# Two modulated layers: gated attention hybrid, bidirectional state-space mixer, feed-forward blocks

A Trainium2 kernel in Tile, and a series of changes to it. Each change is traced through the code, then its result is given.

The kernel keeps `x` as 16 tiles of [128, 256] in SBUF and runs a hybrid attention stage, a state-space stage and feed-forward stages over it. Weights come in as `raw` tiles on the sync queue, and `next_half` turns all but those of `w_st` into high and low halves that `cut` hands to the matmuls. Modulation columns come from `ada` tiles, which `ada_sum` multiplies by the broadcast row `cond` on the Vector engine, while part of one gate is summed on the PE from `condT`. Pools with fixed slot counts (`wp`, `ev`, `pso`, `ps1`, `psm` and stage pools) hold the temporaries, and a tile's first write waits until the earlier tile in its slot has been read. The waits between engines are generated from the tiles' reads and writes.

## The inputs

The reference program's inputs, by name, type and shape:

~~~text
x: float32 [1, 256, 2048]
c: float32 [1, 2048]
positions: int32 [1, 256]
ada_w: float32 [2, 2048, 12288]
ada_b: float32 [2, 12288]
norm_mix_g: float32 [2, 2048]
norm_ffn_g: float32 [2, 2048]
ffn_w1: float32 [2, 2048, 8192]
ffn_w2: float32 [2, 8192, 2048]
hyb_w_in: float32 [1, 2048, 3136]
sgu_norm_g: float32 [1, 1024]
sgu_w: float32 [1, 8, 128, 128]
sgu_b: float32 [1, 8, 128]
mla_q_norm_g: float32 [1, 512]
mla_kv_norm_g: float32 [1, 512]
mla_w_uq: float32 [1, 512, 1536]
mla_w_ukv: float32 [1, 512, 2048]
hyb_w_out: float32 [1, 2048, 2048]
ssm_w_in: float32 [1, 2048, 10368]
ssm_conv_w: float32 [1, 5, 6144]
ssm_conv_b: float32 [1, 6144]
ssm_dt_bias: float32 [1, 2, 64]
ssm_a_log: float32 [1, 2, 64]
ssm_d: float32 [1, 64]
ssm_norm_g: float32 [1, 4096]
ssm_w_out: float32 [1, 4096, 2048]
final_norm_g: float32 [2048]
~~~

## The kernel

This version passes the check below. Parts that the changes do not touch are left out, as marked.

~~~python
import math
from contextlib import ExitStack
import concourse.bass as bass
import concourse.tile as tile
from concourse import mybir
from concourse._compat import with_exitstack
F32 = mybir.dt.float32
F32R = mybir.dt.float32r
I32 = mybir.dt.int32
AF = mybir.ActivationFunctionType
ALU = mybir.AluOpType
AX = mybir.AxisListType
P = 128
S = 256
D = 2048
HALF = D // 2
KT = D // P
EPS = 1e-6
HEADS = 8
SCALE = (128 + 64) ** -0.5
GELU_C = math.sqrt(2.0 / math.pi)
PC = {}
# ... lines 23 to 30 left out
NPRM = _o
CC = {"ident": (0, 128), "rot": (128, 256), "invf": (256, 257), "tf": (257, 769), "tb": (769, 1281)}
NCST = 1281
SH1, SC1, G1, SH2, SC2, G2 = range(6)
ON_PE = (0, G1)
BY_TILE = ((0, SC1), (0, SH1), *((l, j) for l in range(2) for j in (SC2, SH2, G2)))
# ... lines 37 to 56 left out
):
    nc = tc.nc
    keep = ctx.enter_context(tc.tile_pool(name="keep", bufs=1))
    acts = {"A": ctx.enter_context(tc.tile_pool(name="actA", bufs=16))}
    wp = ctx.enter_context(tc.tile_pool(name="wp", bufs=3))
    ev = ctx.enter_context(tc.tile_pool(name="ev", bufs=9))
    pso = ctx.enter_context(tc.tile_pool(name="pso", bufs=4, space=bass.MemoryType.PSUM))
    ps1 = ctx.enter_context(tc.tile_pool(name="ps1", bufs=1, space=bass.MemoryType.PSUM))
    psm = ctx.enter_context(tc.tile_pool(name="psm", bufs=3, space=bass.MemoryType.PSUM))
    dram = ctx.enter_context(tc.tile_pool(name="dram", bufs=1, space=bass.MemoryType.DRAM))
    def sc(dt=F32):
        return ev.tile([P, S], dt, name="s")
    def bank():
        return psm.tile([P, 2 * S], F32, name="m")
    def pair():
        return acts["B"].tile([P, 2, S], F32, name="B")
    def flat(a):
        return a.rearrange("p a t -> p (a t)")
    cT = keep.tile([P, KT], F32, name="cT")
    nc.sync.dma_start(cT, cT_d)
    cst = keep.tile([P, 257], F32, name="cst")
    nc.sync.dma_start(cst, cst_d[:, :257])
    ident = cst[:, 0:128]
    rot = cst[:, 128:256]
    invf = cst[:, 256:257]
    x = keep.tile([P, KT, S], F32, name="x")
    for i in range(4):
        nc.sync.dma_start(x[:, 4 * i:4 * i + 4, :], xT[:, 4 * i:4 * i + 4, :])
    prm = keep.tile([P, NPRM], F32, name="prm")
    nc.sync.dma_start(prm, prm_d)
    for l, j in BY_TILE:
        if j in (SC1, SC2):
            v = prm[:, PC["adab"][0] + (l * 6 + j) * KT:PC["adab"][0] + (l * 6 + j + 1) * KT]
            nc.vector.tensor_scalar(v, v, 1.0, None, op0=ALU.add)
    def pr(name, i=None, n=1):
        a, b = PC[name]
        return prm[:, a:b] if i is None else prm[:, a + i:a + i + n]
    avg = {}
    for n in (D, 512):
        avg[n] = keep.tile([P, P], F32, name=f"avg{n}")
        nc.vector.memset(avg[n], 1.0 / n)
    epsc = keep.tile([P, 2], F32, name="epsc")
    nc.vector.memset(epsc[:, 0:1], EPS)
    nc.vector.memset(epsc[:, 1:2], 4.0 * EPS)
    eps1 = epsc[:, 0:1]
    nc.scalar.activation(condT := keep.tile([P, KT], F32, name="condT"), cT, AF.Tanh, scale=0.5)
    nc.vector.scalar_tensor_tensor(condT, condT, 1.0, cT, op0=ALU.add, op1=ALU.mult)
    nc.vector.tensor_scalar(condT, condT, 0.5, None, op0=ALU.mult)
    def spread_cond(pool):
        cond = pool.tile([P, D], F32, name="cond")
        nc.gpsimd.dma_start(cond, cr_d[0].partition_broadcast(P))
        for i in range(4):
            v = cond[:, i * 512:(i + 1) * 512]
            pc = bank()
            nc.scalar.activation(pc, v, AF.Tanh, scale=0.5)
            nc.vector.scalar_tensor_tensor(v, pc, 1.0, v, op0=ALU.add, op1=ALU.mult)
        return cond
    stream = {"src": [], "next": 0, "cur": [], "halves": [], "used": 0, "look": 2}
    for a in (w_hyb, *((w_f1[0, :32], w_f2[0, :32], w_f1[0, 32:], w_f2[0, 32:])), w_ssm, w_so,
              *((w_f1[1, :32], w_f2[1, :32], w_f1[1, 32:], w_f2[1, 32:]))):
        stream["src"] += [a[i] for i in range(a.shape[0])]
    rings = {"raw": [0], "whi": [0], "wlo": [0]}
    def more(*pools):
        for name, r in rings.items():
            r[1:] = [(wp, 3)] + [(pool, n[name]) for pool, n in pools if n.get(name)]
        stream["look"] = sum(n for _, n in rings["whi"][1:]) - 1
    def slot(name, width, dt=F32):
        i, pools = rings[name][0], rings[name][1:]
        rings[name][0] += 1
        i %= sum(n for _, n in pools)
        for pool, n in pools:
            if i < n:
                return pool.tile([P, width], dt, name=name, bufs=n)
            i -= n
    more()
    def load(src):
        raw = slot("raw", D)
        nc.sync.dma_start(raw, src)
        return raw
    def next_half():
# ... lines 137 to 147 left out
        if not st["cur"]:
            ada_units()
    def chunk():
        stream["used"] += 1
        return 2 * stream["used"] - 2
    def cut(w, a, n):
        st = stream
        i = w + a // HALF
        while len(st["halves"]) <= i + st["look"] and (st["cur"] or st["next"] < len(st["src"])):
            next_half()
        hi, lo = st["halves"][i]
        a %= HALF
        return hi[:, a:a + n], lo[:, a:a + n]
    def mm(o, w, s, act, first, last, clear=True):
        if o.shape[-1] == S:
            hi, lo = cut(w, s * P, P)
            for n, (a, b) in enumerate(((hi, 0), (hi, 1), (lo, 0))):
                nc.tensor.matmul(
                    o, a, act[:, b, :], start=clear and first and n == 0, stop=last and n == 2,
                    skip_group_check=True,
                )
            return
        mm_hi(o, w, s, act, first)
        mm_lo(o, w, s, act, last)
    def mm_hi(o, w, s, act, first):
        nc.tensor.matmul(o, cut(w, s * P, P)[0], flat(act), start=first, stop=False, skip_group_check=True)
    def mm_lo(o, w, s, act, last):
        nc.tensor.matmul(
            o[:, :S], cut(w, s * P, P)[1], act[:, 0, :], start=False, stop=last, skip_group_check=True
        )
    def acc_tile():
        return pso.tile([P, 2 * S], F32, name="o")
    def spare_bank():
        return ps1.tile([P, 2 * S], F32, name="p1")
    def gemm(hl, single=False):
        o = acc_tile()
        if single:
            o = o[:, :S]
        n = len(hl)
        for k in range(n):
            if k % KT == 0:
                w = chunk()
            if single:
                mm(o, w, k % KT, hl[k], k == 0, k == n - 1)
            elif k % 8 == 0:
                for i in range(k, k + 8):
                    mm_hi(o, w, i % KT, hl[i], i == 0)
                for i in range(k, k + 8):
                    mm_lo(o, w, i % KT, hl[i], i == n - 1)
        return o
    def gemm4(hl, n=None, spare=True, feed=None, hook=None, single=False):
        os = [spare_bank() if spare and m == 0 else acc_tile() for m in range(4)]
        if single:
            os = [o[:, :S] for o in os]
        n = n or len(hl)
        for k in range(n):
            if feed is not None:
                feed(k)
            if k % 4 == 0:
                w = chunk()
            if single:
                for m in range(4):
                    mm(os[m], w, (k % 4) * 4 + m, hl[k], k == 0, k == n - 1)
            elif k % 2:
                for i in (k - 1, k):
                    for m in range(4):
                        mm_hi(os[m], w, (i % 4) * 4 + m, hl[i], i == 0)
                for i in (k - 1, k):
                    for m in range(4):
                        mm_lo(os[m], w, (i % 4) * 4 + m, hl[i], i == n - 1)
            if hook is not None:
                hook(k)
        return os
    def gemm16(hl, feed):
        banks = [spare_bank()] + [acc_tile() for _ in range(4)] + [bank() for _ in range(3)]
        os = [b[:, i * S:(i + 1) * S] for b in banks for i in range(2)]
        for k in range(KT):
            feed(k)
            w = chunk()
            for m in range(16):
                mm(os[m], w, m, hl[k], k == 0, k == KT - 1, m % 2 == 0)
        return os
    def total(o, bias=None, scale=None, out=None):
        if o.shape[-1] == S:
            r = sc() if out is None else out
            if bias is not None:
                nc.scalar.activation(r, o, AF.Identity, bias=bias)
            elif scale is not None:
                nc.scalar.activation(r, o, AF.Copy, scale=scale)
            else:
                nc.scalar.copy(r, o)
            return r
        b = sc()
        if bias is not None:
            nc.scalar.activation(b, o[:, S:], AF.Identity, bias=bias)
        elif scale is not None:
            nc.scalar.activation(b, o[:, S:], AF.Copy, scale=scale)
        else:
            nc.scalar.copy(b, o[:, S:])
        r = sc() if out is None else out
        if scale is not None:
            nc.vector.scalar_tensor_tensor(r, o[:, :S], scale, b, op0=ALU.mult, op1=ALU.add)
        else:
            nc.vector.tensor_tensor(r, o[:, :S], b, op=ALU.add)
        return r
    def split_into(hl, a):
        nc.scalar.copy(hl[:, 0, :], a)
        nc.vector.tensor_tensor(hl[:, 1, :], a, hl[:, 0, :].bitcast(F32), op=ALU.subtract)
        return hl
    def split(a, tag, pool=None):
        return split_into((pool or acts[tag]).tile([P, 2, S], F32R, name=tag), a)
    mod = {(l, j): keep.tile([P, KT], F32, name=f"mod{l}{j}") for l in range(2) for j in range(6)}
    state = {"todo": [], "rate": 0.0, "due": 0.0, "cond": None, "row": None, "pin": 0, "hold": None}
    def ada_unit(l, j, t):
        m = mod[l, j]
        raw = load(ada[(l * 6 + j) * KT + t])
        if (l, j) == ON_PE and t < KT // 2:
            if t == 0:
                state["row"] = spare_bank()
            for i in range(4):
                nc.tensor.matmul(
                    state["row"][32 * i:32 * i + 1, :], condT[:, 2 * t + i // 2:2 * t + i // 2 + 1], raw[:, i * 512:(i + 1) * 512],
                    start=t == 0, stop=t == KT // 2 - 1, skip_group_check=True,
                )
            if t == KT // 2 - 1:
                rows = state["rows"]()
                nc.gpsimd.memset(rows, 0.0)
                for i in range(4):
                    nc.scalar.copy(flat(rows)[32 * i:32 * i + 1, :], state["row"][32 * i:32 * i + 1, :])
                pt = bank()
                for i in range(4):
                    nc.tensor.transpose(pt[:, i * P:(i + 1) * P], flat(rows)[:, i * P:(i + 1) * P], ident)
                v = m[:, 0:KT // 2].rearrange("p (r b) -> p b r", b=4)
                pv = pt.rearrange("p (b d r q) -> p b d r q", b=4, d=2, q=32)
                for d, other in enumerate((pr("adab", (l * 6 + j) * KT, KT // 2).rearrange("p (r b) -> p b r", b=4), v)):
                    nc.vector.tensor_tensor(v, pv[:, :, d, :, 0], other, op=ALU.add)
            return
        if state["hold"] is None:
            ada_sum(l, j, t, raw)
        else:
            state["hold"].append((l, j, t, raw))
    def ada_sum(l, j, t, raw):
        m = mod[l, j]
        ins = nc.vector.scalar_tensor_tensor(
            raw, raw, 0.5, state["cond"], op0=ALU.mult, op1=ALU.mult, accum_out=m[:, t:t + 1]
        )
        if state["pin"]:
            state["pin"] -= 1
            tc.keep_in_program_order(ins)
        if t == KT - 1 and (l, j) not in BY_TILE:
            t0 = KT // 2 if (l, j) == ON_PE else 0
            nc.vector.tensor_tensor(m[:, t0:], m[:, t0:], pr("adab", (l * 6 + j) * KT + t0, KT - t0), op=ALU.add)
    def ada_queue(js, over, skip=0):
        state["todo"] += js
        state["rate"] = len(state["todo"]) / over
        state["due"] = -skip * state["rate"]
    def ada_units():
        state["due"] += state["rate"]
        while state["due"] >= 1.0 and state["todo"]:
            state["due"] -= 1.0
            ada_unit(*state["todo"].pop(0))
    def ada_held():
        held, state["hold"] = state["hold"] or [], None
        for u in held:
            ada_sum(*u)
    def ada_flush():
        while state["todo"]:
            ada_unit(*state["todo"].pop(0))
    def units(*js):
        return [(l, j, t) for l, j in js for t in range(KT)]
    def gains(l, name, j):
        g = keep.tile([P, KT], F32, name=f"gs{l}{name}")
        nc.vector.scalar_tensor_tensor(g, mod[l, j], 1.0, pr(name), op0=ALU.add, op1=ALU.mult)
        return g
    def sumsq(a, acc, first):
        if first:
            nc.scalar.activation(acc, a, AF.Square)
            return
        sq = sc()
        nc.scalar.activation(sq, a, AF.Square)
        nc.vector.tensor_tensor(acc, acc, sq, op=ALU.add)
    def tables():
        tc.keep_in_program_order(nc.scalar.preload_act_table_set("natural_log_exp_and_others"))
# ... lines 331 to 340 left out
    def colmean(parts, n):
        ms = bank()[:, :S]
        for i, a in enumerate(parts):
            nc.tensor.matmul(ms, avg[n], a, start=i == 0, stop=i == len(parts) - 1, skip_group_check=True)
        return ms
    def rms(parts, n):
        r = ev.tile([P, S], F32, name="rstd", bufs=1)
        rsqrts([r], [colmean(parts, n)], eps1)
        return r
    def xstats():
        return keep.tile([P, 2, S], F32, name="xacc", tag="xacc", bufs=1)
    def xstat(acc, t):
        if t == KT - 1:
            tc.keep_in_program_order(nc.vector.tensor_tensor(acc[:, 1, :], x[:, t, :], x[:, t, :], op=ALU.mult))
        else:
            sumsq(x[:, t, :], acc[:, 0, :], t == 0)
    def h_tile(t, r, gs, sh, fast=False):
        n = sc()
        nc.vector.tensor_tensor(n, x[:, t, :], r, op=ALU.mult)
        h = acts["A"].tile([P, 2, S], F32R, name="A")
# ... lines 361 to 367 left out
    def feeder(acc, cols):
        r = rms([acc[:, 0, :], acc[:, 1, :]], D)
        state["pin"] = 3
        hl = []
        def feed(k):
            if k == 1:
                ada_held()
            while len(hl) < min(k + 4, KT):
                t = len(hl)
                hl.append(h_tile(t, r, *cols(t), t < 2))
        return hl, feed
    def need(l, j, t):
        if (l, j, t) in state["todo"]:
            state["todo"].remove((l, j, t))
            ada_unit(l, j, t)
    def bias(l, j, t):
        i = (l * 6 + j) * KT + t
        return pr("adab")[:, i:i + 1]
    def by_tile(l, name, jc, jh, t):
        need(l, jc, t)
        need(l, jh, t)
        gs, sh = mod[l, jc][:, t:t + 1], mod[l, jh][:, t:t + 1]
        nc.vector.scalar_tensor_tensor(gs, gs, bias(l, jc, t), pr(name, t), op0=ALU.add, op1=ALU.mult)
        nc.vector.tensor_tensor(sh, sh, bias(l, jh, t), op=ALU.add)
        return gs, sh
    def columns(gs, sh):
        return lambda t: (gs[:, t:t + 1], sh[:, t:t + 1])
    def add_x(t, o, g):
        for i in range(o.shape[-1] // S):
            nc.vector.scalar_tensor_tensor(
                x[:, t, :], o[:, i * S:(i + 1) * S], g[:, t:t + 1], x[:, t, :], op0=ALU.mult, op1=ALU.add
            )
    def ffn(l, hl, feed, acc, rest, over, then=None, extra=(), done=lambda: None):
        g2 = mod[l, G2]
        with ExitStack() as es:
            fp = es.enter_context(tc.tile_pool(name="fp", bufs=1))
            b2 = None
            more(*extra, (fp, dict(raw=1, whi=1, wlo=1)))
            for half in range(2):
                hid = []
                def f1(o):
                    t = total(o)
                    nc.vector.scalar_tensor_tensor(t, t, 0.0, t, op0=ALU.max, op1=ALU.mult)
                    hid.append(split(t, "B") if len(hid) < 16 else split(t, "B2", b2))
                os = []
                if half == 0:
# ... lines 414 to 416 left out
                    b2 = es.enter_context(tc.tile_pool(name="b2", reuse_waits="tile", bufs=16))
# ... lines 418 to 434 left out
    def rotary(cos, sin, pi_):
# ... lines 436 to 443 left out
        for i in range(4):
            part = math.floor(rest * 2.0 ** e) / 2.0 ** e if i < 3 else rest
            nc.vector.scalar_tensor_tensor(ang, k, -part, ang, op0=ALU.mult, op1=ALU.add)
            rest -= part
            e += 8
        lim = 3.1415925
        nc.vector.tensor_scalar(k, ang, lim, -lim, op0=ALU.min, op1=ALU.max)
        nc.scalar.activation(sin, k, AF.Sin)
        nc.vector.tensor_scalar(ang, ang, math.pi / 2, None, op0=ALU.add)
        nc.vector.tensor_scalar(k, ang, math.pi, None, op0=ALU.is_gt)
        nc.vector.scalar_tensor_tensor(ang, k, -2.0 * math.pi, ang, op0=ALU.mult, op1=ALU.add)
        nc.vector.tensor_scalar(k, ang, lim, -lim, op0=ALU.min, op1=ALU.max)
        nc.scalar.activation(cos, k, AF.Sin)
    def start(cos, sin, first, pool):
        with tc.tile_pool(name="sp", reuse_waits="tile", bufs=1) as sp:
            more((pool, dict(raw=3)), (sp, dict(raw=4)))
            pairs = []
            for i in range(8):
                sq = sp.tile([P, 2, S], F32, name="sq", bufs=3) if i else sp.tile([P, 2, S], F32, name="sq0")
                nc.scalar.activation(sq, x[:, 2 * i:2 * i + 2, :], AF.Square)
                pairs.append(sq)
                if i:
                    nc.vector.tensor_tensor(pairs[0], pairs[0], sq, op=ALU.add)
            r = rms([pairs[0][:, 0, :], pairs[0][:, 1, :]], D)
            hl, h32 = [], []
            def feed(k):
                while len(hl) < min(k + 2, KT):
                    t = len(hl)
                    gs, sh = by_tile(0, "mix0", SC1, SH1, t)
                    n = sp.tile([P, S], F32, name="h32", bufs=4)
                    nc.vector.tensor_tensor(n, x[:, t, :], r, op=ALU.mult)
                    nc.scalar.activation(n, n, AF.Identity, bias=sh, scale=gs)
                    h32.append(n)
                    hl.append(split(n, "A"))
            pi_ = sp.tile([P, S], I32, name="pi", bufs=1)
            nc.gpsimd.dma_start(pi_, pos[0].partition_broadcast(P))
            ov = [[bank(), bank()], [bank(), spare_bank()]]
            oq = [o[:, i * S:(i + 1) * S] for o in [acc_tile() for _ in range(4)] for i in range(2)]
            for kt in range(KT):
                feed(kt)
                if kt == 4:
                    rotary(cos, sin, pi_)
                if kt == KT - 2:
                    state["todo"] = first
                    for _ in range(3):
                        ada_unit(*state["todo"].pop(0))
                w = load(w_st[kt])
                for ch in range(2):
                    for tt in range(2):
                        nc.tensor.matmul(
                            ov[tt][ch], h32[kt][:, tt * P:(tt + 1) * P], w[:, ch * 512:(ch + 1) * 512],
                            start=kt == 0, stop=kt == KT - 1, skip_group_check=True,
                        )
                if kt == KT - 1:
                    more((pool, dict(raw=3)))
                    for _ in range(3):
                        next_half()
                for m in range(8):
                    nc.tensor.matmul(
                        oq[m], w[:, (8 + m) * P:(9 + m) * P], h32[kt],
                        start=kt == 0 and m % 2 == 0, stop=kt == KT - 1, skip_group_check=True,
                    )
        return hl, ov, oq
    def hybrid(acc, pool):
        cos = pool.tile([P, S], F32, name="cos")
        sin = pool.tile([P, S], F32, name="sin")
        gate = units((0, G1))
        rest = [(0, j, t) for t in range(KT) for j in (SC2, SH2)]
        gate = [gate[i // 2 + 8 * (i % 2)] for i in range(16)]
        first, rest = rest[:3], rest[3:]
        while gate:
            first += gate[:2] + rest[:1]
            gate, rest = gate[2:], rest[1:]
        first += rest
        state["todo"] = units((0, SC1), (0, SH1))
        hl, ov, oq = start(cos, sin, first, pool)
        acts["B"] = ctx.enter_context(tc.tile_pool(name="actB", reuse_waits="tile", bufs=16))
        state["rate"] = 1.0
        with ExitStack() as es:
            hp = es.enter_context(tc.tile_pool(name="hp", reuse_waits="tile", bufs=1))
            ht = es.enter_context(tc.tile_pool(name="ht", reuse_waits="tile", bufs=2))
            g1 = mod[0, G1]
            def t512():
                return ht.tile([P, 2, S], F32, name="t512", bufs=3)
            state["rows"] = t512
            accq = hp.tile([P, S], F32, name="accq")
            acck = hp.tile([P, S], F32, name="acck")
            def latent(o, t, a, name):
                r = o
                sumsq(r, a, t == 0)
                hlt = acts["B"].tile([P, 2, S], F32R, name="B")
# ... lines 535 to 558 left out
            def gelu2(dst, src, n):
                a = sc() if n == S else flat(t512())
                nc.scalar.activation(a, src, AF.Square, scale=math.sqrt(0.044715))
                nc.vector.scalar_tensor_tensor(a, a, 1.0, src, op0=ALU.add, op1=ALU.mult)
                nc.scalar.activation(a, a, AF.Tanh, scale=GELU_C)
                nc.vector.scalar_tensor_tensor(dst, a, 1.0, src, op0=ALU.add, op1=ALU.mult)
            mv = hp.tile([P, 2, 2], F32, name="mv")
            rv = hp.tile([P, 2], F32, name="rv")
            sts = [hp.tile([P, 2, 6], F32, name=f"st{tt}") for tt in range(2)]
            def v_gelu(tt, ch):
                gelu2(vg[tt][ch], vg[tt][ch], 512)
                nc.vector.bn_stats(sts[tt][:, ch, :], vg[tt][ch])
                if ch == 1:
                    nc.vector.bn_aggr(mv[:, tt, :], sts[tt])
            rq, rk = accq, acck
            rkc = hp.tile([P, 2], F32, name="rkc")
# ... lines 575 to 585 left out
            def v_norm(tt, ch):
                nc.vector.tensor_scalar(
                    vg[tt][ch], vg[tt][ch], mv[:, tt, 0:1], rv[:, tt:tt + 1], op0=ALU.subtract, op1=ALU.mult
                )
            ug = []
            for g in range(8):
# ... lines 592 to 596 left out
                t = hp.tile([P, S], F32, name=f"u{g}")
# ... lines 598 to 604 left out
            kAB = hp.tile([P, 2, S], F32, name="kAB")
# ... lines 606 to 610 left out
            def half_a():
                if not slots:
                    t = acts["A"].tile([P, 2, S], F32, name="A")
                    slots.extend([t[:, 0, :], t[:, 1, :]])
                return slots.pop(0)
# ... lines 616 to 662 left out
            for ch in range(2):
# ... lines 664 to 674 left out
                for tt in range(2):
                    va[tt, ch] = flat(acts["A"].tile([P, 2, S], F32, name="A"))
                    nc.scalar.activation(va[tt, ch], ov[tt], AF.Copy, scale=rkc[:, tt:tt + 1])
            mixed += [split(t, "B") for t in ug]
            def head_scores(h):
                s = bank()
                sv = s.rearrange("p (a t) -> p a t", a=2)
                for qt in range(2):
                    c = slice(qt * P, (qt + 1) * P)
                    nc.tensor.matmul(sv[:, qt, :], qn[h][:, c], kn[h], start=True, stop=False, skip_group_check=True)
                    nc.tensor.matmul(
                        sv[:, qt, :], qr[h // 2][:, c], kAB[:, h % 2, :], start=False, stop=True, skip_group_check=True
                    )
                mx = ht.tile([P, 2], F32, name="mx")
                nc.vector.tensor_reduce(mx, sv, axis=AX.X, op=ALU.max)
                nc.vector.tensor_scalar(mx, mx, -SCALE, None, op0=ALU.mult)
                p = t512()
                sm = ht.tile([P, 2], F32, name="sm")
                for qt in range(2):
                    nc.scalar.activation(
                        p[:, qt, :], sv[:, qt, :], AF.Exp, bias=mx[:, qt:qt + 1], scale=SCALE, accum_out=sm[:, qt:qt + 1]
                    )
                nc.vector.reciprocal(sm, sm)
                for qt in range(2):
                    nc.scalar.activation(p[:, qt, :], p[:, qt, :], AF.Copy, scale=sm[:, qt:qt + 1])
                return p
            def head_out(h, p):
                pt = bank().rearrange("p (a t) -> p a t", a=2)
                for qt in range(2):
                    for kt in range(2):
                        nc.tensor.transpose(pt[:, kt, qt * P:(qt + 1) * P], p[:, qt, kt * P:(kt + 1) * P], ident)
                ps = t512()
                nc.scalar.copy(ps, pt)
                o = bank()[:, :S]
                for kt in range(2):
                    nc.tensor.matmul(
                        o, va[kt, h // 4][:, (h % 4) * P:(h % 4 + 1) * P], ps[:, kt, :], start=kt == 0, stop=kt == 1
                    )
                mixed.append(split(o, "B"))
            ps = {}
            state["rate"] = 1.0
            for h in range(HEADS + 1):
                if h < HEADS:
                    ps[h] = head_scores(h)
                    ada_units()
                if h > 0:
                    head_out(h - 1, ps.pop(h - 1))
            state["rate"] = 0.75
            os = gemm4(mixed, spare=False, single=True)
            for m in range(KT):
                if m == KT - 1:
                    tables()
                if m == 13:
                    state["hold"] = []
                add_x(m, os[m] if m < 4 else gemm(mixed, True), g1)
                xstat(acc, m)
    def mamba(hl, feed):
        y2 = [None] * 32
        with ExitStack() as es:
            mp = es.enter_context(tc.tile_pool(name="mp", reuse_waits="tile", bufs=1))
            mt = es.enter_context(tc.tile_pool(name="mt", reuse_waits="tile", bufs=2))
# ... lines 736 to 739 left out
            hcw = mp.tile([P, 240], F32, name="hcw")
            nc.scalar.mul(hcw, pr("cw"), 0.5)
            hcb = mp.tile([P, 48], F32, name="hcb")
            nc.scalar.mul(hcb, pr("cb"), 0.5)
            xps = [mp.tile([P, S + 4], F32, name=f"xp{i}") for i in range(3)]
# ... lines 745 to 747 left out
            def conv_silu(o, ch, dst):
                xp = xps[cnt[0] % 3]
                cnt[0] += 1
                total(o, out=xp[:, 2:2 + S])
                v = sc()
                nc.scalar.activation(
                    v, xp[:, 0:S], AF.Identity, bias=hcb[:, ch:ch + 1], scale=hcw[:, ch * 5:ch * 5 + 1]
                )
                for i in range(1, 5):
                    nc.vector.scalar_tensor_tensor(
                        v, xp[:, i:i + S], hcw[:, ch * 5 + i:ch * 5 + i + 1], v, op0=ALU.mult, op1=ALU.add
                    )
                th = sc()
                nc.scalar.activation(th, v, AF.Tanh)
                nc.vector.scalar_tensor_tensor(dst, th, 1.0, v, op0=ALU.add, op1=ALU.mult)
            cumD = dram.tile([P, S], F32, name="cumD")
            dtT = mp.tile([P, 2, P], F32, name="dtT")
            cumT = mp.tile([P, 2, P], F32, name="cumT")
            def decay(o):
                dx = total(o, bias=pr("dtb"))
                e, s, s2, q = sc(), sc(), sc(), sc()
                both = pair()
                dt, dA = both[:, 0, :], both[:, 1, :]
                nc.vector.scalar_tensor_tensor(e, dx, -1.0, dx, op0=ALU.mult, op1=ALU.max)
                nc.scalar.activation(e, e, AF.Exp, scale=-1.0)
                nc.vector.tensor_scalar(s, e, 2.0, None, op0=ALU.add)
                nc.vector.reciprocal(s, s)
                nc.vector.tensor_tensor(s, s, e, op=ALU.mult)
                nc.vector.tensor_tensor(s2, s, s, op=ALU.mult)
                nc.vector.tensor_scalar(q, s2, 2.0 / 17, None, op0=ALU.mult)
                for n in (15, 13, 11, 9, 7, 5, 3):
                    nc.vector.scalar_tensor_tensor(q, q, 2.0 / n, s2, op0=ALU.add, op1=ALU.mult)
                nc.vector.scalar_tensor_tensor(q, q, 2.0, s, op0=ALU.add, op1=ALU.mult)
                nc.vector.scalar_tensor_tensor(dt, dx, 0.0, q, op0=ALU.max, op1=ALU.add)
                ea = mt.tile([P, 1], F32, name="ea", bufs=1)
                nc.scalar.activation(ea, pr("alog"), AF.Exp)
                nc.vector.tensor_scalar(dA, dt, ea, -1.0, op0=ALU.mult, op1=ALU.mult)
                return dt, dA
            def sums(dt, dA):
                pt = bank()
                for i, src in enumerate((dt, dA)):
                    for tt in range(2):
                        nc.tensor.transpose(
                            pt[:, (i * 2 + tt) * P:(i * 2 + tt + 1) * P], src[:, tt * P:(tt + 1) * P], ident
                        )
                dAT = sc().rearrange("p (a t) -> p a t", a=2)
                nc.scalar.copy(flat(dtT), pt[:, :S])
                nc.scalar.copy(flat(dAT), pt[:, S:])
                pc = bank()
                for d in range(2):
                    for tt in range(2):
                        nc.tensor.matmul(
                            pc[:, d * S:(d + 1) * S], dAT[:, tt, :], tri[d][:, tt, :],
                            start=tt == 0, stop=tt == 1, skip_group_check=True,
                        )
                cum = pair()[:, 0, :]
                nc.scalar.copy(cum[0:64], pc[0:64, 0:S])
                nc.scalar.copy(cum[64:128], pc[64:128, S:])
                nc.gpsimd.dma_start(cumD, cum)
                return cum
            def turn(cum):
                pn = bank()
                for tt in range(2):
                    nc.tensor.transpose(pn[:, tt * P:(tt + 1) * P], cum[:, tt * P:(tt + 1) * P], ident)
                nc.scalar.copy(flat(cumT), pn[:, :S])
            later = []
            step = [0]
            def after(n, fn, *a):
                later.append((step[0] + n, fn, a))
            def tick(n):
                step[0] = n
                due = [t for t in later if t[0] <= n]
                later[:] = [t for t in later if t[0] > n]
                for _, fn, a in due:
                    fn(*a)
            ysqs = []
            class Group:
# ... lines 825 to 836 left out
                def load_cu(self, t):
                    h0 = self.g * 8 + t * 2
                    self.cu[t] = mt.tile([P, 2, 2, S], F32, name="cu", bufs=2)
                    nc.gpsimd.dma_start(
                        self.cu[t], cumD.rearrange("(d h) t -> d h t", d=2)[:, h0:h0 + 2, :].partition_broadcast(P)
                    )
                def b_tile(self, o):
                    self.bT = mt.tile([P, S], F32, name="bT", bufs=1)
                    conv_silu(o, 32 + self.g, self.bT)
                def c_tile(self, o):
                    self.cT = mt.tile([P, S], F32, name="cT", bufs=1)
                    conv_silu(o, 40 + self.g, self.cT)
                def products(self):
# ... lines 850 to 854 left out
                    cb = self.cb = mt.tile([P, 2, 384], F32, name="cb", bufs=1)
                    nc.scalar.copy(cb[:, 0, 0:256], pc[:, 0:256])
                    nc.scalar.copy(cb[:, 1, 128:384], pc[:, 256:512])
                    def side(dst, src, sign):
                        nc.gpsimd.affine_select(
                            dst, src, pattern=[[sign, P]], compare_op=ALU.is_ge, fill=0.0, base=0,
                            channel_multiplier=-sign,
                        )
# ... lines 863 to 866 left out
                def x_tile(self, t, o):
                    xt = self.xs[t] = mt.tile([P, S], F32, name="xs", bufs=4)
                    conv_silu(o, self.g * 4 + t, xt)
                def x_tokens(self, t):
                    if t == 0:
                        self.xT = mt.tile([P, 2, 512], F32, name="xT", bufs=1)
                    px = bank()
                    for tt in range(2):
                        nc.tensor.transpose(px[:, tt * P:(tt + 1) * P], self.xs[t][:, tt * P:(tt + 1) * P], ident)
                    nc.scalar.copy(
                        self.xT[:, :, t * P:(t + 1) * P], px[:, :S].rearrange("p (a q) -> p a q", a=2)
                    )
                def weights(self, t, hh):
                    h = self.g * 8 + t * 2 + hh
                    w = self.ws[t, hh] = mt.tile([P, 2, 384], F32, name="ww", bufs=4)
                    for tt in range(2):
                        fi = slice(0, 256) if tt == 0 else slice(128, 256)
                        bi = slice(0, 128) if tt == 0 else slice(0, 256)
                        nf = fi.stop - fi.start
                        nc.scalar.activation(
                            w[:, tt, 0:nf], self.cu[t][:, 0, hh, fi], AF.Relu, bias=cumT[:, tt, h:h + 1], scale=-1.0
                        )
                        nc.scalar.activation(
                            w[:, tt, nf:384], self.cu[t][:, 1, hh, bi], AF.Relu,
                            bias=cumT[:, tt, 64 + h:65 + h], scale=-1.0,
                        )
                    nc.scalar.activation(w, w, AF.Exp, scale=-1.0)
                    for tt, cut_ in enumerate((256, 128)):
                        for d, (c0, c1) in enumerate(((0, cut_), (cut_, 384))):
                            nc.vector.scalar_tensor_tensor(
                                w[:, tt, c0:c1], w[:, tt, c0:c1], dtT[:, tt, d * 64 + h:d * 64 + h + 1],
                                self.cb[:, tt, c0:c1], op0=ALU.mult, op1=ALU.mult,
                            )
                    nc.vector.tensor_tensor(w[:, :, 0:P], w[:, :, 0:P], w[:, :, 256:384], op=ALU.add)
                def z_tile(self, t, o):
                    z = total(o, scale=0.5)
                    zt = self.zt[t] = mt.tile([P, S], F32, name="zt", bufs=3)
                    nc.scalar.activation(zt, z, AF.Tanh)
                    nc.vector.scalar_tensor_tensor(zt, zt, 1.0, z, op0=ALU.add, op1=ALU.mult)
                def y_tile(self, t):
                    j = self.g * 4 + t
                    py = spare_bank()
                    for n, (tt, i0, i1, w0) in enumerate(((0, 0, 256, 0), (1, 128, 256, 0), (1, 0, 128, 128))):
                        for hh in range(2):
                            c0 = t * P + hh * 64
                            nc.tensor.matmul(
                                py[hh * 64:(hh + 1) * 64, i0:i1], self.xT[:, tt, c0:c0 + 64],
                                self.ws[t, hh][:, tt, w0:w0 + i1 - i0], start=n == 0, stop=n == 2, skip_group_check=True,
# ... lines 915 to 922 left out
                    if t == 0:
                        ysqs.append(mt.tile([P, S], F32, name="ysq", bufs=4))
# ... lines 925 to 930 left out
                def norms(g0):
                    m = bank()
                    ms = [m[:, n * S:(n + 1) * S] for n in range(2)]
                    for n in range(2):
                        nc.tensor.matmul(ms[n], avg[512], ysqs[g0 + n], start=True, stop=True)
                    rsqrts(ysqs[g0:g0 + 2], ms, eps1)
                @staticmethod
                def scale_y(j):
                    nc.vector.scalar_tensor_tensor(
                        y2[j], y2[j], pr("sn", j), ysqs[j // 4], op0=ALU.mult, op1=ALU.mult
                    )
            os = gemm4(hl, KT, feed=feed, single=True)
            dt, dA = decay(os[0])
            for g in range(8):
                gr = Group(g)
                tiles_ = [gr.b_tile, gr.c_tile] + [lambda o, t=t: gr.x_tile(t, o) for t in range(4)]
                tiles_ += [lambda o, t=t: gr.z_tile(t, o) for t in range(4)]
                for i, fn in enumerate(tiles_):
                    if g == 7 and i == 8:
                        more()
                    o = os[1 + i] if g == 0 and i < 3 else gemm(hl, True)
                    if g == 0 and i == 2:
                        cum = sums(dt, dA)
                    if g == 0 and i == 5:
                        turn(cum)
                    if g > 0 or i >= 4:
# ... lines 957 to 962 left out
            Group.norms(6)
        def rest(k):
            j = 16 + k
            if j < 32:
                if j >= 24:
                    Group.scale_y(j)
                ya.append(split(y2[j], "B") if j < 31 else split_into(last, y2[j]))
        return ya, rest
    def mamba_out(ya, rest, acc, pool):
        with tc.tile_pool(name="op", reuse_waits="tile", bufs=1) as op:
            def hook(k):
                rest(k)
                if k == 6:
                    more((op, dict(raw=2)))
# ... lines 977 to 988 left out
    last = keep.tile([P, 2, S], F32R, name="last")
    with tc.tile_pool(name="c1", bufs=1, side="right") as c1:
        state["cond"] = spread_cond(c1)
        cx_stack = ExitStack()
        cx = cx_stack.enter_context(tc.tile_pool(name="cx", bufs=1, reuse_waits="tile", side="right"))
# ... lines 994 to 1002 left out
    c2 = ctx.enter_context(tc.tile_pool(name="c2", reuse_waits="tile", bufs=1))
# ... lines 1004 to 1012 left out
_ORDER = ["xT", "cT", "cr", "pos", "prm", "cst", "wsT", "bs", "ada", "w_st", "w_hyb", "w_f1", "w_f2", "w_ssm", "w_so"]
def _layout(inp):
# ... lines 1015 to 1017 left out
    def cols(v):
        return np.asarray(v).reshape(-1, P).T
    def tiles(w):
        k, n = w.shape
        return w.reshape(k // P, P, n // P, P).transpose(2, 1, 0, 3)
    def first4(w):
        t = tiles(w[:, :512])
        t = t.reshape(4, P, -1, 4, P)
        return t.transpose(2, 1, 3, 0, 4).reshape(-1, P, KT * P)
    def first16(w):
        return w[:, :D].reshape(-1, P, D)
    def wide(w):
        k = w.shape[0]
        return w.reshape(k // 512, 4, P, 512).transpose(0, 2, 1, 3).reshape(k // 512, P, D)
    def deep(w):
        t = tiles(w)
        n = t.shape[0]
        return t.reshape(n, P, 2, KT * P).transpose(0, 2, 1, 3).reshape(2 * n, P, KT * P)
# ... lines 1036 to 1051 left out
    for m in range(P):
        if m % 64 < 32:
            rot[m + 32, m] = -1.0
        else:
            rot[m - 32, m] = 1.0
    half = 32
    invf = (10000.0 ** (-np.arange(half) / half)).astype(f32)
    i = np.arange(S)
    tf = np.concatenate([(np.arange(P)[:, None] + P * t <= i[None, :]) for t in range(2)], axis=1).astype(f32)
    tb = np.concatenate([(np.arange(P)[:, None] + P * t >= i[None, :]) for t in range(2)], axis=1).astype(f32)
    a["cst"] = np.concatenate([np.eye(P, dtype=f32), rot, np.tile(invf, 4)[:, None], tf, tb], axis=1)
    a["wsT"] = inp["sgu_w"][0].transpose(2, 0, 1).reshape(P, 8 * P)
    a["bs"] = inp["sgu_b"][0].reshape(-1)
    ada = inp["ada_w"].transpose(0, 2, 1).reshape(192, P, D).copy()
    l, j = ON_PE
    ada[(l * 6 + j) * KT:(l * 6 + j) * KT + KT // 2] = (
        inp["ada_w"][l][:, j * D:j * D + D // 2].reshape(KT // 2, 2, P, D // 2).transpose(0, 2, 1, 3).reshape(KT // 2, P, D)
    )
    a["ada"] = ada
    w = inp["hyb_w_in"][0]
    u, v, q, kv, kp = np.split(w, [1024, 2048, 2560, 3072], axis=1)
    uq = inp["mla_w_uq"][0].reshape(512, HEADS, 192)
    uq = np.concatenate([uq[:, :, :128].reshape(512, -1), uq[:, :, 128:].reshape(512, -1)], axis=1)
    ukv = inp["mla_w_ukv"][0].reshape(512, HEADS, 256)
    def small(wm):
        t = tiles(wm)
        return t.reshape(t.shape[0] // 4, 4, P, 4, P).transpose(0, 2, 1, 3, 4).reshape(-1, P, D)
    wo = inp["hyb_w_out"][0]
    uv = ukv[:, :, 128:].reshape(512, 1024)
    a["w_st"] = np.concatenate([v.reshape(KT, P, 1024), q.reshape(KT, P, 512), kv.reshape(KT, P, 512)], axis=2)
    a["w_hyb"] = np.concatenate([
        flat(tiles(u)), flat(tiles(np.concatenate([kp, kp], axis=1))),
        small(uq), small(ukv[:, :, :128].reshape(512, 1024)), wide(uv[:, :512]), wide(uv[:, 512:]),
# ... lines 1085 to 1102 left out
def kernel(**inputs):
# ... lines 1104 to 1109 left out
    for name in _ORDER:
        a = _np.ascontiguousarray(laid[name])
        arrays[f"in_{name}_dram"] = a
        args.append(nc.dram_tensor(f"in_{name}_dram", a.shape, mybir.dt.from_np(a.dtype), kind="ExternalInput").ap())
    args.append(nc.dram_tensor("out_0_dram", (P, KT, S), F32, kind="ExternalOutput").ap())
# ... lines 1115 to 1120 left out
~~~

## The check

Each version is built for the chip and then run in the instruction-level simulator with its race detector on. The run must end, and the outputs must be finite and agree with the reference within bounds. A version can fail by a data race (a PSUM bank conflict among them), a semaphore race, a deadlock, NaN or inf, wrong values, a read of memory that it has not written, or a refusal by the build. The simulator fills memory that was never written with NaN and refuses most reads of bytes that still belong to an earlier tile. Tile gives a tile its slot at its first write; tiles of one tag take their slots in the order in which the code first writes them, while other ready work may be reordered; a deadlock over slots is found when the kernel is built.

## Change 1, to the kernel above

~~~diff
--- before.py
+++ after.py
@@ -456,7 +456,7 @@
         nc.scalar.activation(cos, k, AF.Sin)
     def start(cos, sin, first, pool):
         with tc.tile_pool(name="sp", reuse_waits="tile", bufs=1) as sp:
-            more((pool, dict(raw=3)), (sp, dict(raw=4)))
+            more((pool, dict(raw=3)), (sp, dict(raw=2, whi=1, wlo=1)))
             pairs = []
             for i in range(8):
                 sq = sp.tile([P, 2, S], F32, name="sq", bufs=3) if i else sp.tile([P, 2, S], F32, name="sq0")
~~~

Inside `start`, the change replaces the four extra `raw` slots drawn from `sp` with two `raw` slots, one `whi` slot and one `wlo` slot. Two things are to be checked: whether the shorter `raw` ring lets every `w_st` and `ada` load reuse a slot without a cycle of waits, and whether every half that `next_half` makes lies in a slot that outlives `sp`.

`slot` takes its counter modulo the ring's sum, so `raw` now has 3 + 3 + 2 = 8 slots. `start` loads 32 `ada` tiles through `by_tile`, 16 `w_st` tiles and three tiles from `first`. `state["hold"]` is still `None`, so each `ada` tile is read by the `ada_sum` issued right after its load, which otherwise needs only `state["cond"]`. Each `w` is read by matmuls on `h32[kt]`, built in `feed` ahead of `load(w_st[kt])`. Every reader that frees a slot therefore depends only on loads issued before it, and no load waits on a reader that waits on it.

`look` becomes 3 + 1 - 1 = 3, but `cut` is its reader, and this loop calls `load` and feeds `w` to the PE directly. The three `next_half` calls follow `more((pool, dict(raw=3)))`, which returns `whi` and `wlo` to `(wp, 3)` and `raw` to `wp` and `pool`. Those halves lie in `wp`, entered on `ctx`, which outlives `sp`. Some `w` tiles sit in `sp`, but their matmuls are issued inside the `with`.

Verdict: it passes the check.

Result: the version passed the check.

## Change 2, to the kernel above

~~~diff
--- before.py
+++ after.py
@@ -261,7 +261,8 @@
     def ada_unit(l, j, t):
         m = mod[l, j]
         raw = load(ada[(l * 6 + j) * KT + t])
-        if (l, j) == ON_PE and t < KT // 2:
+        if (l, j) == ON_PE:
+            half, t = divmod(t, KT // 2)
             if t == 0:
                 state["row"] = spare_bank()
             for i in range(4):
@@ -277,9 +278,10 @@
                 pt = bank()
                 for i in range(4):
                     nc.tensor.transpose(pt[:, i * P:(i + 1) * P], flat(rows)[:, i * P:(i + 1) * P], ident)
-                v = m[:, 0:KT // 2].rearrange("p (r b) -> p b r", b=4)
+                t0 = half * (KT // 2)
+                v = m[:, t0:t0 + KT // 2].rearrange("p (r b) -> p b r", b=4)
                 pv = pt.rearrange("p (b d r q) -> p b d r q", b=4, d=2, q=32)
-                for d, other in enumerate((pr("adab", (l * 6 + j) * KT, KT // 2).rearrange("p (r b) -> p b r", b=4), v)):
+                for d, other in enumerate((pr("adab", (l * 6 + j) * KT + t0, KT // 2).rearrange("p (r b) -> p b r", b=4), v)):
                     nc.vector.tensor_tensor(v, pv[:, :, d, :, 0], other, op=ALU.add)
             return
         if state["hold"] is None:
@@ -289,7 +291,7 @@
     def ada_sum(l, j, t, raw):
         m = mod[l, j]
         ins = nc.vector.scalar_tensor_tensor(
-            raw, raw, 0.5, state["cond"], op0=ALU.mult, op1=ALU.mult, accum_out=m[:, t:t + 1]
+            raw, raw, 1.0, state["cond"], op0=ALU.mult, op1=ALU.mult, accum_out=m[:, t:t + 1]
         )
         if state["pin"]:
             state["pin"] -= 1
@@ -509,7 +511,7 @@
         sin = pool.tile([P, S], F32, name="sin")
         gate = units((0, G1))
         rest = [(0, j, t) for t in range(KT) for j in (SC2, SH2)]
-        gate = [gate[i // 2 + 8 * (i % 2)] for i in range(16)]
+        gate, late = gate[:8], gate[8:]
         first, rest = rest[:3], rest[3:]
         while gate:
             first += gate[:2] + rest[:1]
@@ -712,11 +714,13 @@
                     )
                 mixed.append(split(o, "B"))
             ps = {}
-            state["rate"] = 1.0
+            state["rate"] = 0.0
+            for t in range(KT // 2):
+                need(0, G1, t)
             for h in range(HEADS + 1):
                 if h < HEADS:
                     ps[h] = head_scores(h)
-                    ada_units()
+                    ada_unit(*late[h])
                 if h > 0:
                     head_out(h - 1, ps.pop(h - 1))
             state["rate"] = 0.75
@@ -1064,9 +1068,11 @@
     a["bs"] = inp["sgu_b"][0].reshape(-1)
     ada = inp["ada_w"].transpose(0, 2, 1).reshape(192, P, D).copy()
     l, j = ON_PE
-    ada[(l * 6 + j) * KT:(l * 6 + j) * KT + KT // 2] = (
-        inp["ada_w"][l][:, j * D:j * D + D // 2].reshape(KT // 2, 2, P, D // 2).transpose(0, 2, 1, 3).reshape(KT // 2, P, D)
-    )
+    for half in range(2):
+        a0, c0 = (l * 6 + j) * KT + half * (KT // 2), j * D + half * (D // 2)
+        ada[a0:a0 + KT // 2] = (
+            inp["ada_w"][l][:, c0:c0 + D // 2].reshape(KT // 2, 2, P, D // 2).transpose(0, 2, 1, 3).reshape(KT // 2, P, D)
+        )
     a["ada"] = ada
     w = inp["hyb_w_in"][0]
     u, v, q, kv, kp = np.split(w, [1024, 2048, 2560, 3072], axis=1)
~~~

The change moves the second half of the `ON_PE` gate to the PE, runs it during the head loop, and sets the constant in `ada_sum` to 1.0. Two things are to be checked: whether `ada_sum`'s constant times the factor that `spread_cond` leaves in `cond` is one, and whether `state["row"]` completes its first-half sum before `late[0]` takes the `spare_bank` again.

`spread_cond` is untouched: `pc` becomes tanh(v/2), and `v` becomes (`pc` + 1) · v. Since silu(v) = v · (1 + tanh(v/2)) / 2, `cond` holds twice silu. `condT` gets the same two steps and then a `tensor_scalar` by 0.5, so it holds silu once. With the constant 1.0, `ada_sum` accumulates raw · 2 · silu, and the product of the two factors is two instead of one.

The first eight gate units stand in `first`, and the loop over `need(0, G1, t)` runs any that remain before the heads. Unit 7 copies `state["row"]` out with `nc.scalar.copy` before `late[0]` asks for the one `ps1` buffer, whose new tile waits for those reads. The row is complete when it is replaced.

Of the 192 `ada` tiles, 16 go to the PE with the right factor; the other 176 belong to `ada_sum`. In `start`, `by_tile` already forms (2m + b + 1) · gain where (m + b + 1) · gain is due, so every normalised tile is scaled wrongly and the outputs are wrong.

Verdict: it gives wrong values.

Result: the version gave wrong values.

~~~text
output 0 (1, 256, 2048): relative error 6.666e-01 (under 2e-2 is asked for); farthest at (0, 223, 351): -20.66570281982422 for 382.6693115234375
~~~

## Change 3, to the kernel above

~~~diff
--- before.py
+++ after.py
@@ -84,10 +84,6 @@
         nc.sync.dma_start(x[:, 4 * i:4 * i + 4, :], xT[:, 4 * i:4 * i + 4, :])
     prm = keep.tile([P, NPRM], F32, name="prm")
     nc.sync.dma_start(prm, prm_d)
-    for l, j in BY_TILE:
-        if j in (SC1, SC2):
-            v = prm[:, PC["adab"][0] + (l * 6 + j) * KT:PC["adab"][0] + (l * 6 + j + 1) * KT]
-            nc.vector.tensor_scalar(v, v, 1.0, None, op0=ALU.add)
     def pr(name, i=None, n=1):
         a, b = PC[name]
         return prm[:, a:b] if i is None else prm[:, a + i:a + i + n]
@@ -159,22 +155,16 @@
         a %= HALF
         return hi[:, a:a + n], lo[:, a:a + n]
     def mm(o, w, s, act, first, last, clear=True):
+        hi, lo = cut(w, s * P, P)
         if o.shape[-1] == S:
-            hi, lo = cut(w, s * P, P)
             for n, (a, b) in enumerate(((hi, 0), (hi, 1), (lo, 0))):
                 nc.tensor.matmul(
                     o, a, act[:, b, :], start=clear and first and n == 0, stop=last and n == 2,
                     skip_group_check=True,
                 )
             return
-        mm_hi(o, w, s, act, first)
-        mm_lo(o, w, s, act, last)
-    def mm_hi(o, w, s, act, first):
-        nc.tensor.matmul(o, cut(w, s * P, P)[0], flat(act), start=first, stop=False, skip_group_check=True)
-    def mm_lo(o, w, s, act, last):
-        nc.tensor.matmul(
-            o[:, :S], cut(w, s * P, P)[1], act[:, 0, :], start=False, stop=last, skip_group_check=True
-        )
+        nc.tensor.matmul(o, hi, flat(act), start=first, stop=False, skip_group_check=True)
+        nc.tensor.matmul(o[:, :S], lo, act[:, 0, :], start=False, stop=last, skip_group_check=True)
     def acc_tile():
         return pso.tile([P, 2 * S], F32, name="o")
     def spare_bank():
@@ -187,13 +177,7 @@
         for k in range(n):
             if k % KT == 0:
                 w = chunk()
-            if single:
-                mm(o, w, k % KT, hl[k], k == 0, k == n - 1)
-            elif k % 8 == 0:
-                for i in range(k, k + 8):
-                    mm_hi(o, w, i % KT, hl[i], i == 0)
-                for i in range(k, k + 8):
-                    mm_lo(o, w, i % KT, hl[i], i == n - 1)
+            mm(o, w, k % KT, hl[k], k == 0, k == n - 1)
         return o
     def gemm4(hl, n=None, spare=True, feed=None, hook=None, single=False):
         os = [spare_bank() if spare and m == 0 else acc_tile() for m in range(4)]
@@ -205,16 +189,8 @@
                 feed(k)
             if k % 4 == 0:
                 w = chunk()
-            if single:
-                for m in range(4):
-                    mm(os[m], w, (k % 4) * 4 + m, hl[k], k == 0, k == n - 1)
-            elif k % 2:
-                for i in (k - 1, k):
-                    for m in range(4):
-                        mm_hi(os[m], w, (i % 4) * 4 + m, hl[i], i == 0)
-                for i in (k - 1, k):
-                    for m in range(4):
-                        mm_lo(os[m], w, (i % 4) * 4 + m, hl[i], i == n - 1)
+            for m in range(4):
+                mm(os[m], w, (k % 4) * 4 + m, hl[k], k == 0, k == n - 1)
             if hook is not None:
                 hook(k)
         return os
~~~

The change removes the addition of 1.0 to the `adab` columns of `SC1` and `SC2`, and issues each k-step's high and low matmuls together through `mm`. Two things are to be checked: whether `by_tile` still yields one plus the modulation times the gain, and whether each output bank's `start` matmul precedes every other matmul of its sum in the new order.

`by_tile` computes `gs` as (`gs` + `bias(l, jc, t)`) · `pr(name, t)`, and `bias` reads the `adab` column of `prm`. The removed loop was what put 1.0 into those columns for `SC1` and `SC2`. `ada_sum` leaves the plain sum m in `gs`, since pairs in `BY_TILE` get no bias there. Now `gs` is (m + b) · gain, whereas `gains` still writes its own 1.0 for the scales it forms. In `start`, `nc.scalar.activation(n, n, AF.Identity, bias=sh, scale=gs)` applies that scale to the normalised tile, so the whole unmodulated term x · r · gain is missing from layer 0's input.

In `mm`, a 512-column output gets its `hi` matmul with `start=first` and then its `lo` matmul with `start=False` on the first 256 columns. At k = 0 each bank thus meets `start` first; each output of `gemm4` is a bank of its own. The Trainium skill's page "TensorE: Matmul & The Clock Gate" states that matmuls complete in program order, so the sums hold.

The missing 1 alone makes the outputs wrong.

Verdict: it gives wrong values.

Result: the version gave wrong values.

~~~text
output 0 (1, 256, 2048): relative error 1.327e+00 (under 2e-2 is asked for); farthest at (0, 53, 1824): -403.3768310546875 for 489.9556884765625
~~~

## Change 4, to the kernel above

~~~diff
--- before.py
+++ after.py
@@ -104,15 +104,16 @@
     nc.vector.tensor_scalar(condT, condT, 0.5, None, op0=ALU.mult)
     def spread_cond(pool):
         cond = pool.tile([P, D], F32, name="cond")
-        nc.gpsimd.dma_start(cond, cr_d[0].partition_broadcast(P))
         for i in range(4):
-            v = cond[:, i * 512:(i + 1) * 512]
             pc = bank()
-            nc.scalar.activation(pc, v, AF.Tanh, scale=0.5)
-            nc.vector.scalar_tensor_tensor(v, pc, 1.0, v, op0=ALU.add, op1=ALU.mult)
+            for j in range(4):
+                dg = ev.tile([P, P], F32, name="dg", bufs=2)
+                nc.vector.tensor_scalar(dg, ident, condT[:, 4 * i + j:4 * i + j + 1], float(D), op0=ALU.mult, op1=ALU.mult)
+                nc.tensor.matmul(pc[:, j * P:(j + 1) * P], avg[D], dg, start=True, stop=True)
+            nc.scalar.copy(cond[:, i * 512:(i + 1) * 512], pc)
         return cond
     stream = {"src": [], "next": 0, "cur": [], "halves": [], "used": 0, "look": 2}
-    for a in (w_hyb, *((w_f1[0, :32], w_f2[0, :32], w_f1[0, 32:], w_f2[0, 32:])), w_ssm, w_so,
+    for a in (w_st, w_hyb, *((w_f1[0, :32], w_f2[0, :32], w_f1[0, 32:], w_f2[0, 32:])), w_ssm, w_so,
               *((w_f1[1, :32], w_f2[1, :32], w_f1[1, 32:], w_f2[1, 32:]))):
         stream["src"] += [a[i] for i in range(a.shape[0])]
     rings = {"raw": [0], "whi": [0], "wlo": [0]}
@@ -159,8 +160,8 @@
         a %= HALF
         return hi[:, a:a + n], lo[:, a:a + n]
     def mm(o, w, s, act, first, last, clear=True):
+        hi, lo = cut(w, s * P, P)
         if o.shape[-1] == S:
-            hi, lo = cut(w, s * P, P)
             for n, (a, b) in enumerate(((hi, 0), (hi, 1), (lo, 0))):
                 nc.tensor.matmul(
                     o, a, act[:, b, :], start=clear and first and n == 0, stop=last and n == 2,
@@ -261,7 +262,8 @@
     def ada_unit(l, j, t):
         m = mod[l, j]
         raw = load(ada[(l * 6 + j) * KT + t])
-        if (l, j) == ON_PE and t < KT // 2:
+        if (l, j) == ON_PE:
+            half, t = divmod(t, KT // 2)
             if t == 0:
                 state["row"] = spare_bank()
             for i in range(4):
@@ -277,9 +279,10 @@
                 pt = bank()
                 for i in range(4):
                     nc.tensor.transpose(pt[:, i * P:(i + 1) * P], flat(rows)[:, i * P:(i + 1) * P], ident)
-                v = m[:, 0:KT // 2].rearrange("p (r b) -> p b r", b=4)
+                t0 = half * (KT // 2)
+                v = m[:, t0:t0 + KT // 2].rearrange("p (r b) -> p b r", b=4)
                 pv = pt.rearrange("p (b d r q) -> p b d r q", b=4, d=2, q=32)
-                for d, other in enumerate((pr("adab", (l * 6 + j) * KT, KT // 2).rearrange("p (r b) -> p b r", b=4), v)):
+                for d, other in enumerate((pr("adab", (l * 6 + j) * KT + t0, KT // 2).rearrange("p (r b) -> p b r", b=4), v)):
                     nc.vector.tensor_tensor(v, pv[:, :, d, :, 0], other, op=ALU.add)
             return
         if state["hold"] is None:
@@ -295,8 +298,7 @@
             state["pin"] -= 1
             tc.keep_in_program_order(ins)
         if t == KT - 1 and (l, j) not in BY_TILE:
-            t0 = KT // 2 if (l, j) == ON_PE else 0
-            nc.vector.tensor_tensor(m[:, t0:], m[:, t0:], pr("adab", (l * 6 + j) * KT + t0, KT - t0), op=ALU.add)
+            nc.vector.tensor_tensor(m, m, pr("adab", (l * 6 + j) * KT, KT), op=ALU.add)
     def ada_queue(js, over, skip=0):
         state["todo"] += js
         state["rate"] = len(state["todo"]) / over
@@ -509,7 +511,7 @@
         sin = pool.tile([P, S], F32, name="sin")
         gate = units((0, G1))
         rest = [(0, j, t) for t in range(KT) for j in (SC2, SH2)]
-        gate = [gate[i // 2 + 8 * (i % 2)] for i in range(16)]
+        gate, late = gate[:8], gate[8:]
         first, rest = rest[:3], rest[3:]
         while gate:
             first += gate[:2] + rest[:1]
@@ -712,11 +714,13 @@
                     )
                 mixed.append(split(o, "B"))
             ps = {}
-            state["rate"] = 1.0
+            state["rate"] = 0.0
+            for t in range(KT // 2):
+                need(0, G1, t)
             for h in range(HEADS + 1):
                 if h < HEADS:
                     ps[h] = head_scores(h)
-                    ada_units()
+                    ada_unit(*late[h])
                 if h > 0:
                     head_out(h - 1, ps.pop(h - 1))
             state["rate"] = 0.75
@@ -1064,9 +1068,11 @@
     a["bs"] = inp["sgu_b"][0].reshape(-1)
     ada = inp["ada_w"].transpose(0, 2, 1).reshape(192, P, D).copy()
     l, j = ON_PE
-    ada[(l * 6 + j) * KT:(l * 6 + j) * KT + KT // 2] = (
-        inp["ada_w"][l][:, j * D:j * D + D // 2].reshape(KT // 2, 2, P, D // 2).transpose(0, 2, 1, 3).reshape(KT // 2, P, D)
-    )
+    for half in range(2):
+        a0, c0 = (l * 6 + j) * KT + half * (KT // 2), j * D + half * (D // 2)
+        ada[a0:a0 + KT // 2] = (
+            inp["ada_w"][l][:, c0:c0 + D // 2].reshape(KT // 2, 2, P, D // 2).transpose(0, 2, 1, 3).reshape(KT // 2, P, D)
+        )
     a["ada"] = ada
     w = inp["hyb_w_in"][0]
     u, v, q, kv, kp = np.split(w, [1024, 2048, 2560, 3072], axis=1)
~~~

The change builds `cond` on the PE from `condT`, puts `w_st` first in `stream["src"]`, and moves the second half of the `ON_PE` gate to the PE. Two things are to be checked: whether the 0.5 in `ada_sum` fits the factor that the new `cond` carries, and whether the sources that `next_half` takes match the weights each `chunk` caller expects.

`dg` is `ident` times one column of `condT` times 2048, and `avg[D]` holds 1/2048 everywhere. Each matmul sums over partitions, so every row of `pc` receives `condT` itself. `condT` was already multiplied by 0.5 after the (tanh + 1) · c step, so it holds silu once, and `nc.scalar.copy` puts silu once into `cond`. `ada_sum` still multiplies by 0.5, so each accumulated column is half of its modulation. `by_tile` uses such columns from the first `feed` of `start`, and the scales and shifts are wrong there.

`w_st` has `KT` = 16 entries of [128, 2048]. `start` loads them itself with `load(w_st[kt])`, yet they now stand as the first 16 items of `stream["src"]`, and `stream["next"]` starts at 0. The first `chunk` returns 0, so its caller receives halves of `w_st[0]` instead of `w_hyb[0]`, and every later caller is 16 sources behind.

This second fault has the same shapes, so nothing refuses it. The halved modulation is met first, because the stream is opened only at `kt == KT - 1` of `start`.

Verdict: it gives wrong values.

Result: the version gave wrong values.

~~~text
output 0 (1, 256, 2048): relative error 1.409e+00 (under 2e-2 is asked for); farthest at (0, 211, 1204): -643.2559204101562 for 174.59124755859375
~~~

## Change 5, to the kernel above

~~~diff
--- before.py
+++ after.py
@@ -261,7 +261,8 @@
     def ada_unit(l, j, t):
         m = mod[l, j]
         raw = load(ada[(l * 6 + j) * KT + t])
-        if (l, j) == ON_PE and t < KT // 2:
+        if (l, j) == ON_PE:
+            half, t = divmod(t, KT // 2)
             if t == 0:
                 state["row"] = spare_bank()
             for i in range(4):
@@ -277,9 +278,10 @@
                 pt = bank()
                 for i in range(4):
                     nc.tensor.transpose(pt[:, i * P:(i + 1) * P], flat(rows)[:, i * P:(i + 1) * P], ident)
-                v = m[:, 0:KT // 2].rearrange("p (r b) -> p b r", b=4)
+                t0 = half * (KT // 2)
+                v = m[:, t0:t0 + KT // 2].rearrange("p (r b) -> p b r", b=4)
                 pv = pt.rearrange("p (b d r q) -> p b d r q", b=4, d=2, q=32)
-                for d, other in enumerate((pr("adab", (l * 6 + j) * KT, KT // 2).rearrange("p (r b) -> p b r", b=4), v)):
+                for d, other in enumerate((pr("adab", (l * 6 + j) * KT + t0, KT // 2).rearrange("p (r b) -> p b r", b=4), v)):
                     nc.vector.tensor_tensor(v, pv[:, :, d, :, 0], other, op=ALU.add)
             return
         if state["hold"] is None:
@@ -295,8 +297,7 @@
             state["pin"] -= 1
             tc.keep_in_program_order(ins)
         if t == KT - 1 and (l, j) not in BY_TILE:
-            t0 = KT // 2 if (l, j) == ON_PE else 0
-            nc.vector.tensor_tensor(m[:, t0:], m[:, t0:], pr("adab", (l * 6 + j) * KT + t0, KT - t0), op=ALU.add)
+            nc.vector.tensor_tensor(m, m, pr("adab", (l * 6 + j) * KT, KT), op=ALU.add)
     def ada_queue(js, over, skip=0):
         state["todo"] += js
         state["rate"] = len(state["todo"]) / over
@@ -509,11 +510,11 @@
         sin = pool.tile([P, S], F32, name="sin")
         gate = units((0, G1))
         rest = [(0, j, t) for t in range(KT) for j in (SC2, SH2)]
-        gate = [gate[i // 2 + 8 * (i % 2)] for i in range(16)]
+        gate, late = gate[:8], gate[8:]
         first, rest = rest[:3], rest[3:]
         while gate:
-            first += gate[:2] + rest[:1]
-            gate, rest = gate[2:], rest[1:]
+            first += gate[:1] + rest[:2]
+            gate, rest = gate[1:], rest[2:]
         first += rest
         state["todo"] = units((0, SC1), (0, SH1))
         hl, ov, oq = start(cos, sin, first, pool)
@@ -712,11 +713,11 @@
                     )
                 mixed.append(split(o, "B"))
             ps = {}
-            state["rate"] = 1.0
+            state["rate"] = 0.0
             for h in range(HEADS + 1):
                 if h < HEADS:
                     ps[h] = head_scores(h)
-                    ada_units()
+                    ada_unit(*late[h])
                 if h > 0:
                     head_out(h - 1, ps.pop(h - 1))
             state["rate"] = 0.75
@@ -1064,9 +1065,11 @@
     a["bs"] = inp["sgu_b"][0].reshape(-1)
     ada = inp["ada_w"].transpose(0, 2, 1).reshape(192, P, D).copy()
     l, j = ON_PE
-    ada[(l * 6 + j) * KT:(l * 6 + j) * KT + KT // 2] = (
-        inp["ada_w"][l][:, j * D:j * D + D // 2].reshape(KT // 2, 2, P, D // 2).transpose(0, 2, 1, 3).reshape(KT // 2, P, D)
-    )
+    for half in range(2):
+        a0, c0 = (l * 6 + j) * KT + half * (KT // 2), j * D + half * (D // 2)
+        ada[a0:a0 + KT // 2] = (
+            inp["ada_w"][l][:, c0:c0 + D // 2].reshape(KT // 2, 2, P, D // 2).transpose(0, 2, 1, 3).reshape(KT // 2, P, D)
+        )
     a["ada"] = ada
     w = inp["hyb_w_in"][0]
     u, v, q, kv, kp = np.split(w, [1024, 2048, 2560, 3072], axis=1)
~~~

The change computes both halves of the `ON_PE` gate on the PE, spreads the first half more thinly through `first`, and runs the second half in the head loop. Two things are to be checked: whether all eight first-half units have left `state["todo"]` before `late[0]` replaces `state["row"]`, and whether `rows` finds a `t512` slot beside the `p` and `ps` tiles.

`first` opens with three `rest` units, then repeats one gate unit and two others, so gate unit g stands at index 3 + 3g and unit 7 at index 24. `start` pops three. Afterwards `rate` is 1.0, and 0.4 from the `low_rank` chunks on, and `next_half` calls `ada_units` when a source is used up. The `w_hyb` list printed before the output weights holds 8 + 1 + 3 + 2 + 1 + 1 = 16 sources. With `look` at 2, 34 halves make 17 sources, the first finished in `start` at rate 0. Nine sources at 1.0 and seven at 0.4 pop 11 units, to index 13; the last gate unit among them is unit 3. Units 4 to 7 stay queued. The heads then set `rate` to 0.0 and call `ada_unit(*late[h])`, and `late[0]` replaces `state["row"]` with the first half's sum never copied out.

At h = 7, `p` of heads 6 and 7 hold two of the three `t512` slots, and `rows` takes the one freed by head 5, so that place holds.

`late[7]` writes columns 8 to 15 of `mod[0, G1]`. `gemm4` uses four sources at 0.75, which pops indices 14 to 16. `add_x(0, ...)` then reads `g[:, 0:1]`, which nothing has written.

Verdict: it reads memory that it has not written, or goes out of bounds.

Result: the version read memory that it had not written, or went out of bounds.

~~~text
RuntimeError: Attempt to read data for sbuf tensor mod02_105 (id: 16) accessed memory that's uninitialized
~~~
